# A change to a kernel

A Trainium2 kernel in raw Bass. Each change is traced through the code before it is run; then its result is given, and at the end why.

## The inputs

From the reference program:

~~~python
D_MODEL = 1024
BATCH = 1
SEQ = 256
DEPTH = 2
MLA_HEADS = 6
MLA_Q_RANK = 384
MLA_KV_RANK = 256
MLA_NOPE = 64
MLA_ROPE = 32
MLA_QK = MLA_NOPE + MLA_ROPE
MLA_V = 64
DIFF_HEADS = 4
DIFF_QK = 64
DIFF_V = 2 * DIFF_QK
GQA_HEADS = 6
GQA_KV_HEADS = 2
GQA_GROUP = GQA_HEADS // GQA_KV_HEADS
GQA_DIM = 64
GRID_W = 64
Q_BLOCK = 128
ROPE_THETA = 10000.0
EPS = 1e-6
FFN_HIDDEN = -(-(8 * D_MODEL) // (3 * 256)) * 256
IN_SIZES = [
    MLA_Q_RANK, MLA_KV_RANK, MLA_ROPE,
    DIFF_HEADS * 2 * DIFF_QK, DIFF_HEADS * 2 * DIFF_QK, DIFF_HEADS * DIFF_V,
    GQA_HEADS * GQA_DIM, GQA_KV_HEADS * GQA_DIM, GQA_KV_HEADS * GQA_DIM,
]
IN_WIDTH = sum(IN_SIZES)
IN_OFFSETS = [int(v) for v in np.cumsum(IN_SIZES)[:-1]]
MIX_WIDTH = MLA_HEADS * MLA_V + DIFF_HEADS * DIFF_V + GQA_HEADS * GQA_DIM
HEAD_DIM = 64
NA_HEADS = 8
NA_WIDTH = NA_HEADS * HEAD_DIM
NA_KH_MAX = 8
NA_KW = 16
NA_QCOLS = 16
NA_KCOLS = NA_QCOLS + NA_KW
SW_HEADS = 8
SW_KV_HEADS = 2
SW_WINDOW = 128
def setup_inputs(seed=0):
    out = dict(first_inputs(seed))
    for name, value in second_inputs(seed + 1).items():
        if name != "x":
            out[name + "_2"] = value
    return out
def setup_inputs(seed=0):
    import zlib
    import numpy as np
    out = dict(_drawn_inputs(seed))
    spreads = {}
    factors = {'mla_q_norm': 8.0,
     'mla_kv_norm': 8.0,
     'mla_q_gain': 8.0,
     'mla_k_gain': 8.0,
     'diff_q_gain': 4.109,
     'diff_k_gain': 3.832,
     'diff_out_gain': 4.325,
     'gqa_q_gain': 8.0,
     'gqa_k_gain': 8.0,
     'ffn_norm': 3.022,
     'emb_ln_g_2': 7.748,
     'emb_ln_b_2': 7.743,
     'b_gate_2': 34.288,
     'na_rpb_2': 8.0,
     'sw_sink_2': 64.0}
    for name, (base, spread) in spreads.items():
        noise = np.random.default_rng([zlib.crc32(name.encode()), seed]).standard_normal(out[name].shape)
        drawn = base * np.exp(spread * noise) if base else spread * noise
        out[name] = __import__('jax').numpy.asarray(drawn.astype(out[name].dtype))
    for name, factor in factors.items():
        out[name] = (out[name] * factor).astype(out[name].dtype)
    return out
~~~

## The kernel

This version passes the check below. Parts that the changes do not touch are left out, as marked.

~~~python
import math
from contextlib import ExitStack
import numpy as np
import concourse.bass as bass
from concourse import mybir
F32 = mybir.dt.float32
F32R = mybir.dt.float32r
I32 = mybir.dt.int32
U32 = mybir.dt.uint32
ALU = mybir.AluOpType
ACT = mybir.ActivationFunctionType
AX = mybir.AxisListType
P = 128
S = 256
TB = S // P
D = 1024
KD = D // P
LAYERS = 2
# ... lines 19 to 23 left out
MH, MQR, MKVR, MNOPE, MROPE, MV = 6, 384, 256, 64, 32, 64
MQK = MNOPE + MROPE
DH, DQ = 4, 64
DV = 2 * DQ
GH, GKV, GD = 6, 2, 64
C_CQ, C_CKV = 0, MQR
C_KR = C_CKV + MKVR
C_DQ = C_KR + MROPE
C_DK = C_DQ + 2 * DH * DQ
C_GQ = C_DK + 2 * DH * DQ
C_GK = C_GQ + GH * GD
C_GV = C_GK + GKV * GD
C_DV = C_GV + GKV * GD
W_IN1 = C_DV + DH * DV
MIX = MH * MV + DH * DV + GH * GD
O_ORDER = [3, 4, 5, 6, 0, 1, 2, 7, 8, 9]
FF1 = 2816
HD = 64
# ... lines 42 to 60 left out
def chunks_in1():
    return [(C_CQ, MQR), (C_CKV, MKVR + MROPE), (C_DQ, 2 * DH * DQ), (C_DK, 2 * DH * DQ), (C_DV, DH * DV),
            (C_GQ, GH * GD), (C_GK, 2 * GKV * GD)]
# ... lines 64 to 66 left out
def halves_of(width):
    return 2 if width == 256 else 4
# ... lines 69 to 76 left out
N_NA = W_NA // P
# ... lines 78 to 102 left out
A_H = 0
A_QA = A_H + TB * W_IN1
A_KV = A_QA + TB * MH * MQK
A_KA = A_KV + TB * MH * (MNOPE + MV)
A_MLA = A_KA + TB * MH * MQK
A_T3 = A_MLA + TB * MH * (MQK + MROPE)
A_END = A_T3 + TB * DV
N_QK1 = 2 * DH + GH // GKV + 1
N_QK = N_QK1 + 2 * MH - 2 * DH
# ... lines 112 to 118 left out
N_MAP1 = 2 * DH + GH + MH
N_MAP2 = NH + SH
B_BT = B_SS + 2 * TB * S
NBT = 5
# ... lines 123 to 127 left out
ROPEW = 2 * (MQK + DQ + GD)
F_MQ, F_MK, F_DQ, F_DK, F_GQ, F_GK = 0, MQK, 2 * MQK, 2 * MQK + DQ, 2 * MQK + 2 * DQ, 2 * MQK + 2 * DQ + GD
R_G, R_GS, R_OG, R_LAM = 0, ROPEW, 2 * ROPEW, 2 * ROPEW + DV
ROWV = R_LAM + 4 * DQ
CG_ATTN, CG_FFN, CG_Q, CG_KV = 0, KD, 2 * KD, 2 * KD + MQR // P
CGW = CG_KV + MKVR // P
# ... lines 134 to 148 left out
    def at(self, d=0):
        return self.base + (self.n + d)
# ... lines 151 to 158 left out
def wait(e, sem, value):
    if not isinstance(value, int) or value > 0:
        e.wait_ge(sem, value)
# ... lines 162 to 169 left out
def build(nc, A):
    ctx = ExitStack()
    with ctx:
# ... lines 173 to 183 left out
        O = sb("O", [P, TB, MIX])
# ... lines 185 to 192 left out
        colg = sb("colg", [P, LAYERS, CGW])
# ... lines 194 to 197 left out
        bank = [ctx.enter_context(nc.psum_tensor(f"bank{i}", [P, 512], F32)) for i in range(8)]
        XS = O[:, :, 0:D]
        H = arena[:, A_H:A_QA].rearrange("p (t n) -> p t n", t=TB)
        QA = arena[:, A_QA:A_KV].rearrange("p (t n) -> p t n", t=TB)
        KV = arena[:, A_KV:A_KA].rearrange("p (t n) -> p t n", t=TB)
        KA = arena[:, A_KA:A_MLA].rearrange("p (t n) -> p t n", t=TB)
# ... lines 204 to 206 left out
        BT = arena[:, B_BT:B_T].rearrange("p (b t n) -> p b t n", b=NBT, t=TB)
# ... lines 208 to 223 left out
        sc_mla = arena[:, A_MLA:A_T3]
        t3 = arena[:, A_T3:A_END]
        hT_hi, hT_lo = x_hi[:, KD:KD + 2, :], x_lo[:, KD:KD + 2, :]
        at = [0]
# ... lines 228 to 246 left out
        og_col = sm(1)
# ... lines 248 to 257 left out
        w_used = sem("w_used")
# ... lines 259 to 281 left out
        acc_act = sem("acc_act")
        acc_dve = sem("acc_dve")
        qk_src = sem("qk_src")
        qk_full = sem("qk_full")
        qk_hi = sem("qk_hi")
        qk_lo = sem("qk_lo")
# ... lines 288 to 306 left out
        og_full, og_done = sem("og_full"), sem("og_done")
# ... lines 308 to 327 left out
        def split_hi(e, st, d):
# ... lines 329 to 331 left out
            wait(e, w_used, st.done(d) - SPLIT)
# ... lines 333 to 342 left out
        class Eng:
            def __init__(self, e, kind):
# ... lines 345 to 347 left out
                self.acc = Count()
# ... lines 349 to 351 left out
                self.qks, self.qk = Count(), Count()
# ... lines 353 to 384 left out
        def tp_stage(E, src, blocks, k0, gain=None, parts=1, banks=(4, 5, 6, 7)):
            e = E.e
            E.pairs = (blocks + 1) // 2
            for b0 in range(0, blocks, 2):
# ... lines 389 to 392 left out
                if E.kind == "pe":
                    wait(e, tp_lo, E.tp.at(1 - len(banks)))
# ... lines 395 to 399 left out
                elif E.kind == "act":
# ... lines 401 to 403 left out
                    else:
                        for b in range(nb):
                            i = nc.scalar.activation(x_hi[:, k0 + b0 + b, :], pb[:, b * S:(b + 1) * S], ACT.Copy,
                                                     scale=gain[:, b0 + b:b0 + b + 1])
# ... lines 408 to 424 left out
        def rsqrt(E, at, n):
            if E.kind == "pool":
                E.e.wait_ge(ms_ready, E.rs.at(1))
                r = slice(at, at + n)
                E.e.tensor_tensor(rs[:, r], ms[:, r], half_c[:, r], ALU.pow).then_inc(rs_ready, 1)
            E.rs.n += 1
# ... lines 431 to 451 left out
        def gemm_cols(E, width, evac_act, evac_dve, fresh=False, aside=None, kn=KD):
            e = E.e
            b = 4 + 2 * (E.acc.n % 2)
            per = HALF // width if kn == KD else 1
            nh = kn // per
            if width == 288 or width == 384:
                nh, per = kn // 2, 2
            if E.kind == "pe":
                wait(e, acc_act, E.acc.at(1 - 2))
                wait(e, acc_dve, E.acc.at(1 - 2))
            for hx in range(nh):
                if fresh:
                    need(E, hx * per)
                def use(wh, wl, hx=hx):
                    stride = HALF // per
                    for j in range(per):
                        k = hx * per + j
                        w = slice(j * stride, j * stride + width)
                        for tb in range(TB):
                            t = slice(tb * P, (tb + 1) * P)
                            i = mm3(e, bank[b + tb][:, 0:width], x_hi[:, k, t], x_lo[:, k, t], wh[:, w], wl[:, w],
# ... lines 473 to 477 left out
            if E.kind == "act":
                e.wait_ge(w_used, E.st.done(-1))
                evac_act(bank[b]).then_inc(acc_act, 1)
            if E.kind == "dve":
                e.wait_ge(w_used, E.st.done(-1))
                evac_dve(bank[b + 1]).then_inc(acc_dve, 1)
            E.acc.n += 1
        def gemm_rows(E, nh, k0, b0=0):
# ... lines 486 to 497 left out
        def scalar_rows(E, fn, b0=0):
# ... lines 499 to 507 left out
        def scales(at, n, d):
            return rs[:, at:at + TB * n].rearrange("p (t h) -> p t h", t=TB).unsqueeze(3).to_broadcast([P, TB, n, d])
        def head_squares(E, x, n, d, at, y):
            e = E.e
            E.link(e.tensor_tensor(heads_view(y, n, d), x, x, ALU.mult))
            E.link(e.tensor_reduce(ms[:, at:at + TB * n], y.rearrange("p (m d) -> p m d", d=d), AX.X, ALU.add))
        def mean_ready(E, at, n, d):
            E.e.tensor_scalar(ms[:, at:at + n], ms[:, at:at + n], 1.0 / d, EPS, ALU.mult, ALU.add).then_inc(ms_ready, 1)
# ... lines 516 to 525 left out
        def pair_of(blk, n=2, w=P):
            return qk_t[0:w, blk:blk + n, :], qk_l[0:w, blk:blk + n, :]
        def unit(E, bk, dst, srcs, w=P, scale=1.0, gains=None, lag=1):
            e = E.e
            hi, lo = dst
            nb = len(srcs)
            pb = bank[bk][0:w, 0:nb * S]
            p3 = pb.rearrange("p (b n) -> p b n", n=S)
            if E.kind == "pe":
                wait(e, qk_lo, E.qk.at(1 - lag))
                for b, src in enumerate(srcs):
                    for tb in range(TB):
                        i = e.transpose(pb[:, b * S + tb * P:b * S + (tb + 1) * P], src(tb), ident[:, :])
                i.then_inc(qk_full, 1)
            if E.kind == "act":
                e.wait_ge(qk_full, E.qk.at(1))
                if gains is None:
                    i = nc.scalar.mul(hi, p3, scale)
                else:
                    for b in range(nb):
                        i = nc.scalar.activation(hi[:, b, :], p3[:, b, :], ACT.Copy, scale=gains[:, b:b + 1])
                i.then_inc(qk_hi, 1)
            if E.kind == "dve":
                e.wait_ge(qk_hi, E.qk.at(1))
                if gains is None:
                    i = e.scalar_tensor_tensor(lo, p3, scale, hi.bitcast(F32), ALU.mult, ALU.subtract)
                else:
                    for b in range(nb):
                        i = e.scalar_tensor_tensor(lo[:, b, :], p3[:, b, :], gains[:, b:b + 1],
                                                   hi[:, b, :].bitcast(F32), ALU.mult, ALU.subtract)
                i.then_inc(qk_lo, 1)
            E.qk.n += 1
            if bk == 2:
                E.b2 = E.qk.at()
        def attention(E, maps, aside, act_copies=False, units=None, lag=1):
            e = E.e
            M = len(maps)
# ... lines 563 to 566 left out
                n = sum(by_act(j) == by_act(m) for j in range(m + 1))
                return (pt_act, E.pa.at(n)) if by_act(m) else (pt_dve, E.pd.at(n))
            def copy(m):
                g = E.map.at(m)
                e.wait_ge(pt_full, g + 1)
                wait(e, o_full, g + 1 - 2)
                src = bank[2][:, :].rearrange("p (k n) -> p k n", k=TB)
                if E.kind == "act":
                    nc.scalar.copy(PT[:, m % 2, :, :], src).then_inc(pt_act, 1)
# ... lines 576 to 585 stand in the diff
                    copy(m)
                m = step
                if m < M:
                    a = maps[m]
                    sbk = bank[m % 2]
                    g = E.map.at(m)
                    sc2 = slice(2 * (m % 4), 2 * (m % 4) + 2)
                    if E.kind == "pe":
                        wait(e, p_ready, g + 1 - 2)
                        e.wait_ge(a.get("made", qk_lo), a["ready"]())
# ... lines 596 to 602 left out
                    if E.kind == "dve":
                        e.wait_ge(s_full, g + 1)
                        if "bias" in a:
                            a["bias_wait"](E)
                            wait(e, p_ready, g + 1 - 2)
# ... lines 608 to 617 left out
                        e.tensor_scalar(negm[:, sc2], mx[:, sc2], -a["scale"], None, ALU.mult).then_inc(mx_done, 1)
                    if E.kind == "act":
                        e.wait_ge(mx_done, g + 1)
                        wait(e, pt_full, g + 1 - 2)
                        if "sink" in a:
                            nc.scalar.activation(esink[:, sc2], negm[:, sc2], ACT.Exp, bias=a["sink"], scale=1.0)
                        for tb in range(TB):
                            src = SS[:, m % 2, tb, :] if "bias" in a else sbk[:, tb * S:(tb + 1) * S]
                            j = 2 * (m % 4) + tb
                            i = nc.scalar.activation(PP[:, m % 2, tb, :], src, ACT.Exp, bias=negm[:, j:j + 1],
                                                     scale=a["scale"], accum_out=psum_[:, j:j + 1])
                        i.then_inc(p_ready, 1)
                m = step - lag
                if 0 <= m < M:
                    g = E.map.at(m)
                    tbk = bank[2]
                    if E.kind == "pe":
# ... lines 635 to 637 left out
                        wait(e, qk_lo, E.b2)
# ... lines 639 to 645 left out
                m = step - lag - 1
                if 0 <= m < M:
                    a = maps[m]
                    g = E.map.at(m)
                    w = a["width"]
                    ob = O_BANK
                    sc2 = slice(2 * (m % 4), 2 * (m % 4) + 2)
                    if E.kind == "pe":
                        if m == 0:
                            wait(e, acc_act, values)
                            wait(e, acc_dve, values)
                        e.wait_ge(*copied(m))
                        wait(e, o_done, g)
# ... lines 659 to 663 left out
                    if E.kind == "dve":
# ... lines 665 to 667 left out
                        if a.get("minus"):
                            E.link(e.tensor_scalar(rsum[:, sc2], rsum[:, sc2], nlam[:, 0:1], None, ALU.mult))
                        e.wait_ge(o_full, g + 1)
                        src = ob[:, 0:TB * w].rearrange("p (t n) -> p t n", t=TB)
                        r = rsum[:, sc2].unsqueeze(2).to_broadcast([P, TB, w])
                        if a.get("minus"):
                            tt = t3[:, 0:TB * w].rearrange("p (t n) -> p t n", t=TB)
                            E.link(e.tensor_tensor(tt, src, r, ALU.mult))
                            i = e.tensor_tensor(a["out"], a["out"], tt, ALU.add)
# ... lines 677 to 685 stand in the diff
            E.pd.n += sum(not by_act(m) for m in range(M))
            E.map.n += M
        def add_to_x(E, alpha, banks):
            e = E.e
            if E.kind == "dve":
                for c in range(2):
                    for tb in range(TB):
                        x = X[:, tb, c * 512:(c + 1) * 512]
                        i = e.scalar_tensor_tensor(x, x, alpha, banks[2 * tb + c][:, :], ALU.mult, ALU.add)
# ... lines 695 to 698 left out
        def copy_act(dst):
            return lambda b: nc.scalar.copy(dst, b)
        def first_layer(E, l):
            e = E.e
            if E.kind == "dve":
# ... lines 704 to 706 left out
                for j in range(2):
                    a = R_LAM + 2 * j * DQ
                    i = e.tensor_tensor_reduce(t1[:, 0:DQ], rowv[:, a:a + DQ], rowv[:, a + DQ:a + 2 * DQ], 1.0, 0.0,
# ... lines 710 to 722 left out
            norm_transposes(E, colg[:, l, CG_ATTN:CG_ATTN + KD], (0, 1, 2, 3))
            nd, ng = 2 * DH, GH + GKV
            at_q, at_k, at_g = 0, TB * nd, 2 * TB * nd
# ... lines 726 to 728 left out
            b_gq, b_cq = 2 * nd // 2, 2 * nd // 2 + gg + 1
            def columns(c, n):
                return H[:, :, c:c + n]
            def four(c, h, d):
                return columns(c, h * d).rearrange("p t (h d) -> p t h d", h=h)
            def blk(src, c, n=P):
                return lambda tb: src[:, tb, c:c + n]
            def evacuated():
                if E.kind == "dve":
                    e.wait_ge(acc_act, E.acc.at())
                    drain_dve(E)
            def rotate(part, c, f, at):
                x = four(c, 8, 64)
                if part == 0:
                    if E.kind == "dve":
                        evacuated()
                        head_squares(E, x, 8, 64, at, t1)
                        mean_ready(E, at, TB * 8, 64)
                    rsqrt(E, at, TB * 8)
                elif E.kind == "dve" and part == 1:
                    E.link(turned(E, x, 8, f, [(0, DQ)], heads_view(t1, 8, 64), heads_view(t2, 8, 64), 0))
                    E.link(e.tensor_tensor(t1, t1, t2, ALU.add))
                elif E.kind == "dve" and part == 2:
                    need_rs(E)
                    e.tensor_tensor(x, heads_view(t1, 8, 64), scales(at, 8, 64), ALU.mult).then_inc(qk_src, 1)
                if part == 2:
                    E.qks.n += 1
            def latent_squares():
                if E.kind == "dve":
                    evacuated()
                    for j, (c, n) in enumerate(((C_CQ, MQR), (C_CKV, MKVR))):
                        for tb in range(TB):
                            m = at_l + 2 * j + tb
                            E.link(e.tensor_tensor_reduce(t1[:, 0:n], H[:, tb, c:c + n], H[:, tb, c:c + n],
# ... lines 763 to 784 stand in the diff
                    e.wait_ge(qk_lo, E.qk.at())
                    e.transpose(bank[0][:, 0:P], rowv[:, R_OG:R_OG + DV], ident[:, :]).then_inc(og_full, 1)
                if E.kind == "act":
                    e.wait_ge(og_full, l + 1)
                    nc.scalar.mul(og_col, bank[0][:, 0:1], 1.0 - lambda_init).then_inc(og_done, 1)
            def chunk(j, aside):
                c, n = chunks_in1()[j]
                def scale_act(b):
                    if c == 0:
                        need_scale(E)
                    return nc.scalar.mul(H[:, 0, c:c + n], b[:, 0:n], rsx[:, 0:1])
                def scale_dve(b):
                    if c == 0:
                        need_scale(E)
                    return e.tensor_scalar(H[:, 1, c:c + n], b[:, 0:n], rsx[:, 1:2], None, ALU.mult)
                gemm_cols(E, n, scale_act, scale_dve, fresh=c == 0, aside=aside)
            def latent_rows(kn, n, b0, tiles, dst, j, aside):
                if E.kind == "act":
                    need_rs(E)
                if E.kind == "pe":
                    e.wait_ge(qk_lo, E.qk.at())
                    if b0 == 4:
                        wait(e, acc_act, E.acc.at())
                        wait(e, acc_dve, E.acc.at())
# ... lines 809 to 818 left out
                E.acc.n += 1
                if E.kind in ("act", "dve"):
                    e.wait_ge(w_used, E.st.done(-1))
                for c in range(2):
                    if E.kind == "act":
                        i = nc.scalar.mul(dst[:, 0, c * n:(c + 1) * n], bank[b0 + 2 * c][:, 0:n], rs[:, j:j + 1])
                    if E.kind == "dve":
                        i = e.tensor_scalar(dst[:, 1, c * n:(c + 1) * n], bank[b0 + 2 * c + 1][:, 0:n],
                                            rs[:, j + 1:j + 2], None, ALU.mult)
                if E.kind == "act":
                    i.then_inc(acc_act, 1)
                if E.kind == "dve":
                    i.then_inc(acc_dve, 1)
# ... lines 832 to 865 stand in the diff
                if E.kind == "dve":
                    y = sc_mla[:, 0:TB * MH * MQK]
                    z = sc_mla[:, TB * MH * MQK:TB * MH * (MQK + MROPE)]
                    q4 = QA.rearrange("p t (h d) -> p t h d", h=MH)
                    k4 = KA.rearrange("p t (h d) -> p t h d", h=MH)
                    kn = KV.rearrange("p t (h d) -> p t h d", h=MH)[:, :, :, 0:MNOPE]
                    kr = columns(C_KR, MROPE).unsqueeze(2)
                    nq_, yk = TB * MH, y[:, 0:TB * MH * MNOPE]
                    yq, zq = heads_view(y, MH, MQK), heads_view(z, MH, MROPE)
                    if step == 0:
                        evacuated()
                        head_squares(E, q4, MH, MQK, 0, y)
                    if step == 1:
                        head_squares(E, kn, MH, MNOPE, nq_, yk)
# ... lines 880 to 883 left out
                        E.link(e.tensor_tensor(m, m, ssk.unsqueeze(2).to_broadcast([P, TB, MH]), ALU.add))
                        mean_ready(E, 0, 2 * nq_, MQK)
                    if step == 2:
                        E.link(turned(E, q4, MH, F_MQ, [(MNOPE, MROPE)], yq, zq, MNOPE))
                        E.link(e.tensor_tensor(yq[:, :, :, MNOPE:MQK], yq[:, :, :, MNOPE:MQK], zq, ALU.add))
                    if step == 3:
                        need_rs(E)
                        E.link(e.tensor_tensor(q4, yq, scales(0, MH, MQK), ALU.mult))
                    if step == 4:
# ... lines 893 to 895 left out
                        E.link(e.tensor_tensor(heads_view(yk, MH, MNOPE), kn,
                                               over_heads(CT[:, :, F_MK:F_MK + MNOPE], MH), ALU.mult))
                        E.link(e.tensor_tensor(kr1, kr1, kr2, ALU.add))
                    if step == 5:
                        e.tensor_tensor(k4[:, :, :, 0:MNOPE], heads_view(yk, MH, MNOPE), scales(nq_, MH, MNOPE), ALU.mult)
                        kb = kr1.rearrange("p (t h d) -> p t h d", t=TB, h=1)
                        for tb in range(TB):
                            r = rs[:, nq_ + tb * MH:nq_ + (tb + 1) * MH].unsqueeze(2).to_broadcast([P, MH, MROPE])
                            i = e.tensor_tensor(k4[:, tb, :, MNOPE:MQK], kb[:, tb].to_broadcast([P, MH, MROPE]), r,
                                                ALU.mult)
                        i.then_inc(qk_src, 1)
                        drain_dve(E)
                if step == 1:
                    rsqrt(E, 0, 2 * TB * MH)
                if step == 5:
                    E.qks.n += 1
            def grouped(part, c, h, f, at):
                x = four(c, h, GD)
                n = TB * h * GD
                y, z = sc_mla[:, 0:n], sc_mla[:, n:2 * n]
                if part == 0:
                    if E.kind == "dve":
                        evacuated()
                        head_squares(E, x, h, GD, at, y)
                        mean_ready(E, at, TB * h, GD)
                    rsqrt(E, at, TB * h)
                elif E.kind == "dve" and part == 1:
                    E.link(turned(E, x, h, f, [(0, GD // 2), (GD // 2, GD // 2)], heads_view(y, h, GD),
                                  heads_view(z, h, GD), 0))
                    E.link(e.tensor_tensor(y, y, z, ALU.add))
                elif E.kind == "dve" and part == 2:
                    need_rs(E)
                    i = e.tensor_tensor(x, heads_view(y, h, GD), scales(at, h, GD), ALU.mult)
                    i.then_inc(qk_src, 1)
# ... lines 930 to 947 stand in the diff
                c, n = chunks_in1()[j]
                per = HALF // n if n == 256 else 2
                for hx in range(KD // per):
                    def use(wh, wl, hx=hx):
                        for i2 in range(per):
                            k = hx * per + i2
                            w = slice(i2 * (HALF // per), i2 * (HALF // per) + n)
                            for tb in range(TB):
# ... lines 956 to 961 left out
                E.acc.n += 1
                if E.kind in ("act", "dve"):
                    e.wait_ge(w_used, E.st.done(-1))
                if E.kind == "act":
                    nc.scalar.mul(H[:, 0, c:c + n], bank[b][:, 0:n], rsx[:, 0:1]).then_inc(acc_act, 1)
                if E.kind == "dve":
                    e.tensor_scalar(H[:, 1, c:c + n], bank[b + 1][:, 0:n], rsx[:, 1:2], None, ALU.mult).then_inc(
                        acc_dve, 1)
            def out_half(n):
                def use(wh, wl):
                    k = O_ORDER[n]
                    for tb in range(TB):
                        t = slice(tb * P, (tb + 1) * P)
                        for c in range(2):
                            w = slice(c * 512, (c + 1) * 512)
                            i = mm3(e, bank[4 + 2 * tb + c][:, :], x_hi[:, k, t], x_lo[:, k, t], wh[:, w], wl[:, w],
                                    n == 0, n == H_O - 1)
                    return i
                if E.kind == "pe":
                    e.wait_ge(qk_lo, E.qk.at())
                    if n == 0:
                        e.wait_ge(acc_act, E.acc.at())
                        e.wait_ge(acc_dve, E.acc.at())
                E.half_step(use)
            def out_unit(bk, k, n, map_end, scale=1.0, lag=1):
                if E.kind == "pe":
                    e.wait_ge(o_done, E.map.at(map_end))
                unit(E, bk, (x_hi[:, k:k + n, :], x_lo[:, k:k + n, :]), [blk(O, (k + i) * P) for i in range(n)],
                     scale=scale, lag=lag)
            ready, made = {}, {}
            def units(step, ask=False):
                if ask:
                    return step in (15, 17, 19, 21)
                if 6 <= step < 6 + MH:
                    h = step - 6
                    if E.kind == "pe":
                        e.wait_ge(qk_src, made["mla"])
# ... lines 999 to 1022 stand in the diff
                    out_unit(2, 2, 1, 2 * DH + 6)
                if step == 19:
                    out_unit(2, 7, 1, 2 * DH + 8)
                if step == 21:
                    out_unit(2, 8, 1, 2 * DH + 10)
# ... lines 1028 to 1052 stand in the diff
            maps = []
            for h in range(DH):
# ... lines 1055 to 1061 stand in the diff
                maps.append(dict(q=(place(2 * h), 0, MQK), k=(place(2 * h + 1), 0, MQK), scale=MQK ** -0.5, width=MV,
                                 ready=lambda h=h: ready[h],
                                 v=lambda kb, h=h: KV[:, kb, h * P + MNOPE:(h + 1) * P],
                                 out=O[:, :, h * MV:(h + 1) * MV]))
            for h in range(GH):
                kv = h // gg
                maps.append(dict(q=(b_gq + h % gg, kv * 64, kv * 64 + 64), k=(b_gq + gg, kv * 64, kv * 64 + 64),
                                 scale=GD ** -0.5, width=GD, ready=lambda: ready[MH],
                                 v=lambda kb, kv=kv: H[:, kb, C_GV + kv * GD:C_GV + (kv + 1) * GD],
# ... lines 1071 to 1078 stand in the diff
            norm_transposes(E, colg[:, l, CG_FFN:CG_FFN + KD], (0, 1))
            if l + 1 < LAYERS:
                pool_tables(E, l + 1)
            else:
                pool_ln(E, 0)
            tail = ffn(E, FF1 // FC, TB, scaled=True)
            if l + 1 == LAYERS:
                return tail
            tail(False)
# ... lines 1088 to 1090 left out
        def ffn(E, nc_, tbs, t0=0, hook=None, scaled=False, chain=0, enter=None):
# ... lines 1092 to 1102 left out
            def gu_half(hx, fresh=False, t0=t0, b0=0, free=False):
# ... lines 1104 to 1112 left out
                if E.kind == "pe" and hx == 0 and not free:
                    wait(e, h_ready, E.ff.at())
# ... lines 1115 to 1148 left out
            def act_mul(b0=0):
                n = E.ff.at(1)
                if E.kind == "act":
                    e.wait_ge(w_used, E.st.done(-1))
                    for tb in range(tbs):
                        i = nc.scalar.activation(SIL[:, tb, :], bank[b0 + tb][:, 0:FC], ACT.Silu,
                                                 scale=rsx[:, tb:tb + 1] if scaled else 1.0)
# ... lines 1156 to 1219 left out
            if enter is not None:
                def part(tb, hx, wh, wl):
# ... lines 1222 to 1228 left out
                enter(part)
# ... lines 1230 to 1311 left out
        def ln_scale(E, tb):
# ... lines 1313 to 1315 left out
            if E.kind == "act":
# ... lines 1317 to 1320 left out
                nc.scalar.activation(msx[:, one], ssx[:, one], ACT.Identity, bias=eps_c,
                                     scale=1.0 / D).then_inc(ln_ms, 1)
# ... lines 1323 to 1361 left out
        def crossing(E, alpha, tail, part):
# ... lines 1363 to 1382 left out
            def halves(tb, hs):
                for h in hs:
# ... lines 1385 to 1387 left out
                    i = part(tb, h, w_hi[:, s % SPLIT, :], w_lo[:, s % SPLIT, :])
                    if tb == 1:
                        i.then_inc(w_used, 1)
            if E.kind == "pe" and part is not None:
# ... lines 1392 to 1396 left out
            if E.kind != "pe" and part is not None:
# ... lines 1398 to 1401 left out
            if part is not None:
# ... lines 1403 to 1417 left out
        def second_mixer(E, l, enter):
# ... lines 1419 to 1440 left out
            def projected(b0, blk, scale):
                for _ in rows_halves(b0):
                    pass
                if E.kind in ("act", "dve"):
                    if E.kind == "act":
                        e.wait_ge(w_used, E.st.done(-1))
                    for j in range(2):
                        hi, lo = pair_of(blk + 2 * j, 2)
                        src = bank[b0 + j][:, :].rearrange("p (b n) -> p b n", n=S)
                        if E.kind == "act":
                            nc.scalar.mul(hi, src, scale).then_inc(proj_hi, 1)
                        else:
                            e.wait_ge(proj_hi, n_proj + blk // 2 + j + 1)
                            e.scalar_tensor_tensor(lo, src, scale, hi.bitcast(F32), ALU.mult,
                                                   ALU.subtract).then_inc(proj_lo, 1)
            def token_halves(b0, c, n):
# ... lines 1457 to 1471 left out
                E.acc.n += 1
                if E.kind in ("act", "dve"):
                    e.wait_ge(w_used, E.st.done(-1))
                if E.kind == "act":
                    nc.scalar.copy(H2[:, 0, at:at + n], bank[b0][:, 0:n]).then_inc(acc_act, 1)
                if E.kind == "dve":
                    e.tensor_copy(H2[:, 1, at:at + n], bank[b0 + 1][:, 0:n]).then_inc(acc_dve, 1)
# ... lines 1479 to 1487 left out
            def values_out():
                E.acc.n += 1
                if E.kind in ("act", "dve"):
                    e.wait_ge(w_used, E.st.done(-1))
                if E.kind == "act":
                    nc.scalar.copy(H2[:, 0, 0:W_NA], bank[4][:, :]).then_inc(acc_act, 1)
                if E.kind == "dve":
                    e.tensor_copy(H2[:, 1, 0:W_NA], bank[5][:, :]).then_inc(acc_dve, 1)
# ... lines 1496 to 1517 left out
            def rotary():
                if E.kind == "dve":
                    e.wait_ge(acc_act, E.acc.at())
# ... lines 1521 to 1536 left out
                    e.engine_nop().then_inc(qk_src, 1)
                E.qks.n += 1
            def turned_unit(bk, j, n):
                if E.kind == "pe":
                    e.wait_ge(qk_src, E.qks.at())
                unit(E, bk, pair_of(2 * N_NA + j, n),
                     [lambda tb, c=W_NA + (j + i) * P: H2[:, tb, c:c + P] for i in range(n)],
                     scale=HD ** -0.5 if j < sg else 1.0, lag=2)
            def pair_unit(bk, p):
                if E.kind == "pe":
                    e.wait_ge(o_done, maps_before + 2 * p + 2)
                unit(E, bk, pair_of(p, 1), [lambda tb: O[:, tb, p * P:(p + 1) * P]], lag=2)
            def branch_half(banks, k, first, last, full=None):
                def use(wh, wl):
                    for bk in banks:
                        for j in (0, 1):
                            b = 2 * (bk % 4) + j
                            w = slice(b * P, (b + 1) * P)
                            i = both3(bank[bk][:, j * S:(j + 1) * S], wh[:, w], wl[:, w], OT_hi[:, k, :],
                                      OT_lo[:, k, :], first and j == 0, last and j == 1)
                        if full is not None and bk != banks[-1]:
# ... lines 1558 to 1560 left out
            def na_half(k):
                if E.kind == "pe" and k == 0:
                    e.wait_ge(qk_lo, E.qk.at())
                    e.wait_ge(gate_raw, n_gate + N_GATE)
                branch_half((6, 7, 4, 5), k, k == 0, k == N_NA - 1)
            def sw_half(k):
                if E.kind == "pe":
                    e.wait_ge(qk_lo, E.qk.at())
# ... lines 1569 to 1595 left out
            def out_half(k):
                if E.kind == "pe":
                    e.wait_ge(yg_lo, (KD // 2) * l + k // 2 + 1)
                    if k == 0:
                        e.wait_ge(na_gated, l + 1)
                def use(wh, wl):
                    for tb in range(TB):
                        i = out_part(tb, k, wh, wl)
                    return i
                E.half_step(use)
# ... lines 1606 to 1628 left out
            def fill(step):
                if step < 3:
                    next(sw_q)
                if step in (4, 5):
                    if step == 4 and E.kind == "pe":
                        wait(e, acc_act, E.acc.at())
                        wait(e, acc_dve, E.acc.at())
# ... lines 1636 to 1638 left out
                if 6 <= step < 14:
                    c = (step - 6) // 2
                    if step % 2 == 0 and E.kind == "pe":
                        e.wait_ge(qk_lo, E.qk.at())
                        wait(e, gate_raw, n_gate + 4 * c - 4)
# ... lines 1644 to 1647 left out
                    if step == 7:
                        turned_unit(4, sg, 1)
                        turned_at.append(E.qk.at())
# ... lines 1651 to 1676 left out
            maps = []
            for h in range(NH):
# ... lines 1679 to 1682 left out
                maps.append(dict(q=(j, p0, p0 + 64), k=(N_NA + j, p0, p0 + 64), scale=1.0,
                                 width=HD, bias=BT[:, h % (NBT - 1)], bias_wait=bias_wait,
                                 v=lambda kb, h=h: H2[:, kb, h * HD:(h + 1) * HD],
                                 made=proj_lo, ready=lambda: n_proj + N_NA,
                                 out=O[:, :, h * HD:(h + 1) * HD]))
            for h in range(SH):
                kv = h // sg
                maps.append(dict(q=(NH + h % sg, kv * 64, kv * 64 + 64), k=(NH + sg, kv * 64, kv * 64 + 64),
                                 scale=1.0, width=HD, bias=BT[:, NBT - 1], bias_wait=lambda E: None,
                                 sink=sinkb[:, h:h + 1],
                                 v=lambda kb, kv=kv: H2[:, kb, W_H2 - P + kv * HD:W_H2 - P + (kv + 1) * HD],
                                 ready=lambda: turned_at[0],
                                 out=O[:, :, W_NA + h * HD:W_NA + (h + 1) * HD]))
            if E.kind == "dve":
                e.wait_ge(bg_in, (l + 1) * 32)
            attention(E, maps, fill)
# ... lines 1699 to 1703 left out
            for k in range(4):
                out_half(k)
# ... lines 1706 to 1801 left out
        def select(E, e_col, part, buf):
            e = E.e
            if E.kind == "dve":
                for tb in range(TB):
                    pos = POS[:, tb * XW:(tb + 1) * XW][:, e_col]
                    e.tensor_scalar(SE[:, tb, :], iota[:, part * P:(part + 1) * P], pos, None, ALU.is_equal)
# ... lines 1808 to 1811 left out
        def gather_piece(E, p, buf, out=bank[2][:, 2 * P:4 * P]):
# ... lines 1813 to 1840 left out
        def scatter(E, buf, first=False, last=False):
            e = E.e
            for tb in range(TB):
                for c in range(2):
                    for part in (YE_hi, YE_lo):
                        i = e.matmul(sum_bank[2 * tb + c][:, :], SET[:, buf, tb * P:(tb + 1) * P],
                                     part[:, c * 512:(c + 1) * 512], start=first and part is YE_hi,
                                     stop=last and part is YE_lo, skip_group_check=True)
            if last:
                i.then_inc(sc_full, 1)
        def experts(E, part):
            e = E.e
            pieces = KD // 2 + 2
            if E.kind == "act" and part == 0:
                n = 2 * D // S + 2
                nc.scalar.mul(qk_t[:, 0:n, :], iota[:, :].unsqueeze(1).to_broadcast([P, n, S]), 0.0).then_inc(ye_zero, 1)
            if E.kind == "pe" and part == 0:
                e.wait_ge(ye_zero, 1)
                scatter(E, 1, first=True)
            select(E, slice(0, 1), part, 0)
            banks = (0, 4, 5, 2, 5, 2)
            for p in range(pieces):
                n = part * pieces + p + 1
                out = bank[banks[p]][:, 2 * P:4 * P]
                if E.kind == "pe":
                    if p == 0:
                        e.wait_ge(se_ready, part * (NE + 1) + 1)
                        if part:
# ... lines 1869 to 1879 left out
            if E.kind == "pe":
                e.wait_ge(xe_lo, part * pieces + KD // 2)
            s0 = E.st.s
            if part == 0:
# ... lines 1884 to 1894 left out
        def expert(E, part, buf, n, nxt):
            e = E.e
            pieces = KD // 2 + 2
            def hook(step):
                if step == 0:
                    select(E, nxt, part, 1 - buf)
                    if E.kind == "pe":
                        e.wait_ge(ye_ready, n - 1)
                        scatter(E, 1 - buf)
                        e.wait_ge(se_ready, n + (part + 1))
# ... lines 1905 to 1922 left out
        def program(E):
# ... lines 1924 to 1942 left out
            def entering(tail, alpha):
                return lambda part: crossing(E, alpha, tail, part)
# ... lines 1945 to 1989 left out
        consts = [(ident[:, :], "ident"), (iota[:, :], "iota"),
                  (router[:, :, :], "router"), (colg[:, :, :], "colg"), (iota8, "iota8"),
# ... lines 1992 to 1995 left out
        def _(sp):
            sp.dma_start(X[:, :, :], A["x"].rearrange("(t p) n -> p t n", p=P)).then_inc(x_in, 16)
            for dst, name in consts:
# ... lines 1999 to 2001 left out
                sp.dma_start(dst, src).then_inc(c_in, 16)
            stream = A["stream"]
            def load(slot, group, part):
                src = stream[group, :, part * HALF:(part + 1) * HALF]
# ... lines 2006 to 2162 left out
~~~

## The check

Each version is built for the chip and then run in the instruction-level simulator with its race detector on. The run must end, and the outputs must be finite and agree with the reference within bounds. A version can fail by a data race, a semaphore race, a deadlock, NaN or inf, wrong values, a read of memory that it has not written, or a refusal by the build. The simulator fills memory that was never written with NaN and refuses most reads of bytes that still belong to an earlier tile.

## Change 1, to the kernel above

~~~diff
--- before.py
+++ after.py
@@ -576,10 +576,6 @@
                 else:
                     e.tensor_copy(PT[:, m % 2, :, :], src).then_inc(pt_dve, 1)
             values = E.acc.at()
-            if E.kind == "pe" and "made" not in maps[0]:
-                e.wait_ge(qk_lo, E.qk.at())
-                wait(e, acc_act, values)
-                wait(e, acc_dve, values)
             for step in range(M + lag + 1):
                 m = step - lag
                 if 0 <= m < M and E.kind == "act" and by_act(m):
@@ -677,9 +673,11 @@
                         else:
                             i = e.tensor_tensor(a["out"], src, r, ALU.mult)
                         i.then_inc(o_done, 1)
+                if units and not units(step, True):
+                    units(step)
                 aside(step)
-                if units:
-                    if E.kind == "pe" and lag <= step < M + lag and units(step, True):
+                if units and units(step, True):
+                    if E.kind == "pe" and step < M + lag:
                         e.wait_ge(*copied(step - lag))
                     units(step)
             E.pa.n += sum(by_act(m) for m in range(M))
@@ -763,22 +761,23 @@
                                                           1.0 / n, EPS, ALU.mult, ALU.add, ms[:, m:m + 1]))
                     e.engine_nop().then_inc(ms_ready, 1)
                 rsqrt(E, at_l, 4)
-            def latent_blocks():
-                if E.kind == "pe":
+            def latent_blocks(which):
+                if E.kind == "pe" and which == 0:
                     e.wait_ge(tp_lo, E.tp.at())
                     e.wait_ge(acc_act, E.acc.at())
                     e.wait_ge(acc_dve, E.acc.at())
                 places = [(pair_of(b_cq), 0, 2), (pair_of(b_cq + 2, 1), 2, 1),
                           ((x_hi[:, KD:KD + nk, :], x_lo[:, KD:KD + nk, :]), nq, nk)]
-                for dst, j, n in places:
-                    g = CG_Q + j
-                    unit(E, 2 + E.qk.n % 2, dst, [blk(H, C_CQ + (j + i) * P) for i in range(n)],
-                         gains=colg[:, l, g:g + n], lag=2)
-            def diff_blocks(c, b0):
+                dst, j, n = places[which]
+                g = CG_Q + j
+                unit(E, 2 + which % 2, dst, [blk(H, C_CQ + (j + i) * P) for i in range(n)],
+                     gains=colg[:, l, g:g + n], lag=2)
+            def diff_blocks(j, q):
+                c, b0 = (C_DQ, 0) if q else (C_DK, DH)
                 if E.kind == "pe":
-                    e.wait_ge(qk_src, E.qks.at())
-                for j in range(0, DH, 2):
-                    unit(E, 2 + E.qk.n % 2, pair_of(b0 + j), [blk(H, c + (j + i) * P) for i in range(2)], lag=2)
+                    e.wait_ge(qk_src, diff_made[q])
+                unit(E, 3 if q else 2, pair_of(b0 + j), [blk(H, c + (j + i) * P) for i in range(2)], lag=2)
+                diff_ready[j // 2] = E.qk.at()
             def gain_column():
                 if E.kind == "pe":
                     e.wait_ge(tab_in, (l + 1) * 48)
@@ -832,34 +831,42 @@
             def beside_dq(hx):
                 if hx == 0:
                     latent_squares()
-                if hx == 1:
-                    latent_blocks()
-                if hx == 2:
+                else:
+                    latent_blocks(hx - 1)
+            def beside_dk(hx):
+                if hx == 0:
                     gain_column()
-            def beside_dk(hx):
                 if hx < 3:
                     rotate(hx, C_DQ, F_DQ, at_q)
+                if hx == 2:
+                    diff_made[1] = E.qks.at()
             def beside_uq(hx):
-                rotate(hx, C_DK, F_DK, at_k)
+                if hx == 1:
+                    rotate(0, C_DK, F_DK, at_k)
+            def beside_ukv(hx):
+                rotate(hx + 1, C_DK, F_DK, at_k)
+                if hx == 1:
+                    diff_made[0] = E.qks.at()
             def beside_dv(hx):
-                if hx == 2:
-                    if E.kind == "pe":
-                        e.wait_ge(acc_act, E.acc.at())
-                        e.wait_ge(acc_dve, E.acc.at())
-                    diff_blocks(C_DK, DH)
+                if hx == 1 and E.kind == "pe":
+                    e.wait_ge(acc_act, E.acc.at())
+                    e.wait_ge(acc_dve, E.acc.at())
+                if hx:
+                    diff_blocks(hx // 3 * 2, hx % 2)
             def nothing(hx):
                 pass
             chunk(0, nothing)
             chunk(1, nothing)
             chunk(2, beside_dq)
+            diff_made, diff_ready = {}, {}
             chunk(3, beside_dk)
-            diff_blocks(C_DQ, 0)
             latent_rows(nq, MH * MQK // 2, 4, pair_of(b_cq, nq), QA, at_l, beside_uq)
             if E.kind == "pe":
                 e.wait_ge(og_done, l + 1)
             latent_rows(nk, MH * (MNOPE + MV) // 2, 0, (x_hi[:, KD:KD + nk, :], x_lo[:, KD:KD + nk, :]), KV, at_l + 2,
-                        nothing)
+                        beside_ukv)
             chunk(4, beside_dv)
+            diff_blocks(2, 0)
             def place(n):
                 return b_cq + n if b_cq + n < N_QK else b_cq + n - N_QK
             def latent_heads(step):
@@ -930,18 +937,20 @@
                     drain_dve(E)
                 if part == 2:
                     E.qks.n += 1
-            def diff_norm(part):
-                x = O[:, :, MH * MV:MH * MV + DH * DV].rearrange("p t (h d) -> p t h d", h=DH)
-                y = sc_mla[:, 0:TB * DH * DV]
+            def diff_norm(h0, part):
+                n = DH // 2
+                at = h0 * TB
+                x = O[:, :, MH * MV + h0 * DV:MH * MV + (h0 + n) * DV].rearrange("p t (h d) -> p t h d", h=n)
+                y = sc_mla[:, 0:TB * n * DV]
                 if part == 0:
                     if E.kind == "dve":
                         drain_dve(E)
-                        head_squares(E, x, DH, DV, 0, y)
-                        mean_ready(E, 0, TB * DH, DV)
-                    rsqrt(E, 0, TB * DH)
+                        head_squares(E, x, n, DV, at, y)
+                        mean_ready(E, at, TB * n, DV)
+                    rsqrt(E, at, TB * n)
                 elif E.kind == "dve":
                     need_rs(E)
-                    e.tensor_tensor(x, x, scales(0, DH, DV), ALU.mult).then_inc(qk_src, 1)
+                    e.tensor_tensor(x, x, scales(at, n, DV), ALU.mult).then_inc(qk_src, 1)
                 if part == 1:
                     E.qks.n += 1
             def column_halves(j, b):
@@ -999,24 +1008,28 @@
                         if step == 8:
                             e.wait_ge(acc_act, E.acc.at())
                             e.wait_ge(acc_dve, E.acc.at())
-                    bk = 6 if step < 8 else 4 + step % 2
-                    unit(E, bk, pair_of(place(2 * h), 2, MQK), [blk(QA, h * MQK, MQK), blk(KA, h * MQK, MQK)], w=MQK)
+                    bk = 6 + step % 2 if step < 8 else 4 + step % 2
+                    unit(E, bk, pair_of(place(2 * h), 2, MQK), [blk(QA, h * MQK, MQK), blk(KA, h * MQK, MQK)], w=MQK,
+                         lag=2)
                     ready[h] = E.qk.at()
+                if step == 11:
+                    if E.kind in ("act", "dve"):
+                        e.wait_ge(og_done, l + 1)
+                    if E.kind == "pe":
+                        e.wait_ge(qk_src, made["diff01"])
+                        e.wait_ge(acc_act, E.acc.at())
+                        e.wait_ge(acc_dve, E.acc.at())
+                    out_unit(6, 3, 2, 2 * DH, scale=og_col[:, 0:1], lag=2)
                 if step == 12 or step == 13:
                     j = 2 * (step - 12)
                     if E.kind == "pe":
                         e.wait_ge(qk_src, made["gq" if j == 0 else "gk"])
-                    unit(E, 4 + step % 2, pair_of(b_gq + j), [blk(H, C_GQ + (j + i) * P) for i in range(2)])
+                    unit(E, 4 + step % 2, pair_of(b_gq + j), [blk(H, C_GQ + (j + i) * P) for i in range(2)], lag=2)
                     ready[MH] = E.qk.at()
                 if step == 13:
-                    if E.kind in ("act", "dve"):
-                        e.wait_ge(og_done, l + 1)
                     if E.kind == "pe":
-                        e.wait_ge(qk_src, made["diff"])
-                        e.wait_ge(acc_act, E.acc.at())
-                        e.wait_ge(acc_dve, E.acc.at())
-                    for j in range(2):
-                        out_unit(6 + j, 3 + 2 * j, 2, 2 * DH, scale=og_col[:, 0:1])
+                        e.wait_ge(qk_src, made["diff23"])
+                    out_unit(7, 5, 2, 2 * DH, scale=og_col[:, 0:1], lag=2)
                 if step == 15:
                     out_unit(2, 0, 2, 2 * DH + 4)
                 if step == 17:
@@ -1028,25 +1041,34 @@
             gq, gkv = column_halves(5, 4), column_halves(6, 6)
             def fill(step):
                 if step in (0, 2, 4, 6, 7):
+                    if step == 0 and E.kind == "pe":
+                        wait(e, acc_act, E.acc.at())
+                        wait(e, acc_dve, E.acc.at())
                     next(gq, None)
-                if step in (8, 10, 11):
+                if step in (8, 9, 10):
                     if step == 8 and E.kind == "pe":
-                        e.wait_ge(qk_lo, E.qk.at())
+                        e.wait_ge(qk_lo, ready[1])
                     next(gkv, None)
-                if step >= 15:
-                    out_half(step - 15)
+                if step >= 14:
+                    out_half(step - 14)
                 if step < 6:
                     latent_heads(step)
                     made["mla"] = E.qks.at()
+                if step == 6:
+                    diff_norm(0, 0)
+                if step == 7:
+                    diff_norm(0, 1)
+                    made["diff01"] = E.qks.at()
                 if step in (7, 8, 9):
                     grouped(step - 7, C_GQ, GH, F_GQ, at_g)
                     made["gq"] = E.qks.at()
+                if step == 10:
+                    diff_norm(DH // 2, 0)
                 if step == 11:
-                    diff_norm(0)
+                    diff_norm(DH // 2, 1)
+                    made["diff23"] = E.qks.at()
                     grouped(0, C_GK, GKV, F_GK, at_g + TB * GH)
                 if step == 12:
-                    diff_norm(1)
-                    made["diff"] = E.qks.at()
                     grouped(1, C_GK, GKV, F_GK, at_g + TB * GH)
                     grouped(2, C_GK, GKV, F_GK, at_g + TB * GH)
                     made["gk"] = E.qks.at()
@@ -1055,7 +1077,7 @@
                 for c in range(2):
                     o = MH * MV + h * DV
                     maps.append(dict(q=(h, c * 64, c * 64 + 64), k=(DH + h, c * 64, c * 64 + 64),
-                                     scale=DQ ** -0.5, width=DV, minus=c == 1, ready=lambda n=E.qk.at(): n,
+                                     scale=DQ ** -0.5, width=DV, minus=c == 1, ready=lambda h=h: diff_ready[h // 2],
                                      v=lambda kb, h=h: H[:, kb, C_DV + h * DV:C_DV + (h + 1) * DV],
                                      out=O[:, :, o:o + DV]))
             for h in range(MH):
@@ -1071,8 +1093,7 @@
                                  out=O[:, :, MH * MV + DH * DV + h * GD:MH * MV + DH * DV + (h + 1) * GD]))
             attention(E, maps, fill, act_copies=True, units=units, lag=2)
             out_unit(2, 9, 1, 0)
-            for n in (8, 9):
-                out_half(n)
+            out_half(9)
             if E.kind == "dve":
                 e.wait_ge(w_used, E.st.done(-1))
             add_to_x(E, 1.0, bank[4:8])
~~~

### Trace

1. The hunks in order.
- `attention` head: PE waits on `qk_lo`, `acc_act`, `acc_dve` before step 0 removed.
- `attention` tail: `units` runs before `aside`, except at steps 15, 17, 19, 21.
- `latent_blocks(which)`: one unit per call, banks 2, 3, 2. `diff_blocks(j, q)`: one unit per call, bank 3 for q and 2 for k, filling `diff_ready`.
- Chunk asides: latent units at chunk 2 hx 1..3; `gain_column` (bank 0) at chunk 3; the DK rotation split over the two `latent_rows`; diff units in and after chunk 4.
- `diff_norm(h0, part)`: two heads at a time, `ms`/`rs` slots 0..3 and 4..7, `sc_mla`.
- `units`: banks 6, 7 then 4, 5, `lag=2`; output units at steps 11 (bank 6) and 13 (bank 7).
- `fill`: gkv at 8, 9, 10; `out_half` from 14; norms at 6, 7, 10, 11.
- maps: `ready` reads `diff_ready[h // 2]`. Tail: only `out_half(9)`.

2. Trip counts in the asides. A 512-wide slice fits twice in a HALF of 1024, so `per` is 2 and `nh` is 4 for chunks 2, 3 and 4. `beside_dq` gives `latent_blocks(0..2)` at hx 1..3, matching three places. `beside_dv` gives (0,1), (0,0), (2,1) at hx 1, 2, 3, and `diff_blocks(2, 0)` follows: all four pairs. The `latent_rows` loop is left out; with kn 3 and 2, the old `beside_uq` needed hx 0..2, so one call per k row fits, and the new code uses hx 1 of uq and hx 0, 1 of ukv. `diff_made` exists before chunk 3, and each engine increments `E.qks.n` in part 2, so the keys exist everywhere.

3. Latent units and banks 2/3. Unit 0 waits `tp_lo` and both acc counts, covering chunks 0 and 1. With `lag=2`, unit 2 (bank 2) waits until unit 0's `qk_lo`. `gain_column` waits all `qk_lo`, and its bank 0 is released to ukv by `e.wait_ge(og_done, l + 1)`. `latent_rows` waits `qk_lo` again, which frees banks 2 and 3 for ukv.

4. Split DK rotation. Can ACT's second `need_rs` hang? It waits for the DK rsqrt, fed by DVE's `mean_ready` in uq hx 1, which waits only for chunk 3's evacuation. No cycle. DVE's own read of latent `rs` follows `need_rs` in the DQ part 2. Is `t1` or `t2` live across storage that another write hits? Their declarations are left out. An alias with QA or KV would already have been unordered against ACT in the old schedule: ACT's evacuations wait no DVE rotation part 1 or 2. So the move onto ukv adds no new overlap with KV that the printed waits formerly prevented. The uq DVE evacuation between parts 0 and 1 writes only QA.

5. Diff units in chunk 4. At hx 1 PE waits `E.acc.at()`, so ukv's banks 0 to 3 are evacuated. Banks run 3, 2, 3, 2; with `lag=2` each reuse waits for the unit two back. PE waits `diff_made[q]`, incremented by DVE before its ukv evacuation. Accumulators sit in banks 4 to 7.

6. Removed waits before attention. Each item they protected:
- score banks 0, 1: PE's wait at chunk 4 hx 1 covers ukv's evacuation;
- q/k blocks: step 0 waits `diff_ready[0]`, step 4 `diff_ready[1]`, each set after the later of its two units;
- bank 2: `wait(e, qk_lo, E.b2)`, and the last unit used bank 2, so all diff units are done;
- `O_BANK`: its bank is declared out of view; if it is bank 3, that same wait at step 2 precedes PV at step 3;
- DV columns of H: at m == 0 PE waits `values`;
- banks 4, 5 for gq: `fill(0)` waits both acc counts.
The second mixer's map 0 has `made`, so it never used the removed block. No protection is lost on printed lines.

7. Reordered `units`: do the dictionary keys exist? Step 6 needs `made["mla"]` (fill 0..5). Step 11 needs `diff01` (fill 7); step 12 `gq` (fill 9); step 13 `gk` (fill 12) and `diff23` (fill 11). fill(8) reads `ready[1]`, set by units(7). All are earlier.

8. Banks 4 to 7 in attention. gq: four halves at 0, 2, 4, 6 in banks 4, 5, evacuated at 7. Units 6 and 7 use banks 6, 7, covered by the acc wait at fill(0). Unit 8 uses bank 4 after PE waits acc including gq. gkv starts in banks 6, 7 at step 8 after `ready[1]`, hence after units 6 and 7. Two halves at 8 and 9, evacuation at 10. Unit order is then 4, 5, 4, 5, 6, 4, 5, 7 for steps 8, 9, 10, 11, 11, 12, 13, 13. Unit 10 waits through 8; unit 11 through 9; unit 12 through the first of step 11; unit 13 past it. Bank 6 at step 11 waits acc including gkv. Bank 7 at 13 follows on the same PE. `out_half(0)` at 14 waits every `qk_lo` and acc. No collision.

9. Overwritten operands. `place(4)` = 16 wraps to block 0, so unit 8 overwrites diff blocks 0, 1. Scores for maps 0 to 7 are issued by step 7, before the unit's transposes; ACT writes only after `qk_full`. The Trainium skill states that matmuls complete in program order on TensorE, so those reads are over. The step 11 unit overwrites `x_hi` blocks 3, 4; the last gkv half was issued at step 9. Closed likewise.

10. `diff_norm`. Heads 0 and 1 are maps 0 to 3; map 3's DVE output is at step 3+3 = 6, earlier in that step than `aside`, and part 0 drains. Heads 2 and 3 end with map 7 at step 10, again before the drain. `y` spans 512 elements of `sc_mla`: latent step 5 drained, and `grouped` part 2 drained at step 9. Rs slots 0..7 are past their latent readers. Part 1 calls `need_rs` before any later rsqrt is counted. The output unit at 11 waits `o_done` for 8 maps, all given by DVE step 10, and transposes columns (3+i)·128 = 384 on: heads 0 and 1. Step 13 takes k 5, 6.

11. `og_col` is read at step 11; ACT and DVE wait `og_done`, produced in chunk 3.

12. Output schedule. M = 20, lag 2, so steps 0..22. `out_half` n = 0..8 at 14..22, then 9: ten halves. k order 3,4,5,6,0,1,2,7,8,9: k 0 at step 18 (unit 15), k 2 at 20 (unit 17), k 7 at 21 (unit 19), k 8 at 22 (unit 21). Bank 2 units wait `copied(step - lag)`; the dropped lower bound is idle at steps 15 up. Weight half order is unchanged.

13. Deadlock across queues. The PE unit waits checked (8: gq evacuation; 11: gkv evacuation and diff01; 13: gk) name work placed in an earlier step on ACT or DVE, which precedes those engines' waits for that unit. No cycle appears.

14. Weighing. No fault is found. The riskiest access is bank 6/7 reuse by gkv at step 8, closed by `e.wait_ge(qk_lo, ready[1])`; next the removed waits, closed by `values`, `E.b2` and the chunk 4 acc wait. Residual doubt lies in unseen aliases and omitted loops. The forecast is a pass.

Verdict before the run: it passes the check (chance of passing: 85 in 100).

### Result

The version passed the check. It also gave the right result on a Trainium2 chip.

## Why change 1 passed

A near version failed with a data race:

~~~text
PsumBankConflict: PSUM bank conflict (core 0): Activation READ(bank4) and the earlier PE WRITE(bank4) both use PSUM bank 4, partitions 0-31, and nothing orders them: the earlier instruction is PE instruction #352 and engine Activation is only synchronized with PE instructions through #339.
Prior Instruction I-2700 :  PE Matmult out=[dt.float32@bank4_set:[[512, 128], [1, 384]]] in=[dt.float32r@w_hi_set+1024:[[4096, 128], [1, 384]], dt.float32r@x_lo_set:[[2560, 128], [1, 128]]] start_tensor_calc=False stop_tensor_calc=False tile_size=(128, 128) tile_position=(0, 0) 
[cut]
~~~

From that version to this one:

~~~diff
--- before.py
+++ after.py
@@ -1042,4 +1042,7 @@
             def fill(step):
                 if step in (0, 2, 4, 6, 7):
+                    if step == 0 and E.kind == "pe":
+                        wait(e, acc_act, E.acc.at())
+                        wait(e, acc_dve, E.acc.at())
                     next(gq, None)
                 if step in (8, 9, 10):
~~~

The easiest break is the wait block deleted before attention's step loop. It held PE on `acc_act` and `acc_dve` until chunk 4 was evacuated. Chunk 4 is the seventh accumulation of the first layer (chunks 0 to 3, two `latent_rows`), so `b = 4 + 2 * (E.acc.n % 2)` puts it in banks 4 and 5. The first `gq` half at step 0, from `column_halves(5, 4)`, writes the same banks. The later wait under `if m == 0` on `values` comes only at step 3, and the q/k waits concern `qk_lo`.

The passing version puts both waits into `fill`, under `step == 0 and E.kind == "pe"`, before `next(gq, None)`.

The near version differs only by lacking those lines. Its message names a PE write to bank 4, #352, 384 columns wide, reading `x_lo_set` at offset 0: the width `GH * GD` at block 0, so the first `gq` half. The ACT read of bank 4 is likely chunk 4's `scale_act`; its instruction is not printed. ACT was synchronized only through #339.

The rule is in the message: two engines' uses of one PSUM bank and partitions need an order. The PSUM page agrees: the hardware does not arbitrate and raises `PSUM_COLLISION`. The near version on a chip: not run.

The trace in hindsight. The forecast was right. Step 6 decided it: "`fill(0)` waits both acc counts" is exactly the pair of waits missing in the near version. Step 14 ranked bank 6/7 reuse first and, in summing up the removed waits, left out this `fill(0)` wait, so the most exposed place was closed but not singled out.

Recounts agree: four `gq` halves, two `gkv` halves, M = 20 with steps 0 to 22, ten output halves, `place(4)` wrapping from 16 to 0.

Steps 2, 4 and 6 leaned on left-out lines: the `latent_rows` loop, the places of `t1` and `t2`, and `O_BANK`. The pass shows no fault there in the check; it does not print those lines.

To carry over. When a blanket wait before a loop is removed, list each PSUM bank it protected and find a new wait before that bank's first write, including writes by work issued beside the loop, such as the first `gq` half.
